# A change to a kernel

A Trainium2 kernel in Tile. Each change is traced through the code before it is run; then its result is given, and at the end why.

## The inputs

From the reference program:

~~~python
D_MODEL = 1024
BATCH = 1
SEQ = 1024
DEPTH = 1
HEAD_DIM = 64
BRANCH_WIDTH = D_MODEL // 2
A_GROUPS = ((128, 1), (512, 4), (2048, 16))
A_HEADS = BRANCH_WIDTH // HEAD_DIM
B_HEADS = BRANCH_WIDTH // HEAD_DIM
B_KV_HEADS = B_HEADS // 4
M_HEADS = 4
M_HEAD_DIM = BRANCH_WIDTH // M_HEADS
N_MEM = 256
GRID_W = 64
ROPE_THETA = 10000.0
Q_BLOCK = 128
NORM_EPS = 1e-6
NEG_INF = -1e30
N_BRANCHES = 3
A_QKV = 3 * len(A_GROUPS) * A_HEADS * HEAD_DIM
B_Q = B_HEADS * HEAD_DIM
B_KV = B_KV_HEADS * HEAD_DIM
M_Q = M_HEADS * M_HEAD_DIM
SPLIT_SIZES = (A_QKV, B_Q, B_KV, B_KV, M_Q, BRANCH_WIDTH, BRANCH_WIDTH, BRANCH_WIDTH, N_BRANCHES * D_MODEL)
IN_WIDTH = A_QKV + B_Q + 2 * B_KV + M_Q + 3 * BRANCH_WIDTH + N_BRANCHES * D_MODEL
kernel_name = 'hybrid_dilated_axial_memory_block'
_drawn_inputs = setup_inputs
def setup_inputs(seed: int = 0) -> dict:
    key = jax.random.key(seed)
    ks = jax.random.split(key, 16)
    nrm = jax.random.normal
    f32 = jnp.float32
    return {
        'x': nrm(ks[0], (BATCH, SEQ, D_MODEL), f32),
        'mem': nrm(ks[1], (BATCH, N_MEM, D_MODEL), f32),
        'g_pre': 1.0 + 0.05 * nrm(ks[2], (DEPTH, D_MODEL), f32),
        'w_in': nrm(ks[3], (DEPTH, D_MODEL, IN_WIDTH), f32) * D_MODEL ** -0.5,
        'b_merge': 0.1 * nrm(ks[4], (DEPTH, N_BRANCHES * D_MODEL), f32),
        'q_norm': 1.0 + 0.05 * nrm(ks[5], (DEPTH, HEAD_DIM), f32),
        'k_norm': 1.0 + 0.05 * nrm(ks[6], (DEPTH, HEAD_DIM), f32),
        'g_mem': 1.0 + 0.05 * nrm(ks[7], (DEPTH, D_MODEL), f32),
        'w_mem_kv': nrm(ks[8], (DEPTH, D_MODEL, 2 * M_Q), f32) * D_MODEL ** -0.5,
        'w_br_a': nrm(ks[9], (DEPTH, BRANCH_WIDTH, D_MODEL), f32) * BRANCH_WIDTH ** -0.5,
        'w_br_b': nrm(ks[10], (DEPTH, BRANCH_WIDTH, D_MODEL), f32) * BRANCH_WIDTH ** -0.5,
        'w_br_m': nrm(ks[11], (DEPTH, BRANCH_WIDTH, D_MODEL), f32) * BRANCH_WIDTH ** -0.5,
        'w_out': nrm(ks[12], (DEPTH, D_MODEL, D_MODEL), f32) * D_MODEL ** -0.5,
        'g_post': 1.0 + 0.05 * nrm(ks[13], (DEPTH, D_MODEL), f32),
    }
def setup_inputs(seed=0):
    import zlib
    import numpy as np
    out = dict(_drawn_inputs(seed))
    spreads = {}
    factors = {'q_norm': 10.486, 'k_norm': 3.782, 'g_mem': 8.0, 'w_br_a': 5.11}
    for name, (base, spread) in spreads.items():
        noise = np.random.default_rng([zlib.crc32(name.encode()), seed]).standard_normal(out[name].shape)
        drawn = base * np.exp(spread * noise) if base else spread * noise
        out[name] = __import__('jax').numpy.asarray(drawn.astype(out[name].dtype))
    for name, factor in factors.items():
        out[name] = (out[name] * factor).astype(out[name].dtype)
    return out
~~~

## The kernel

This version passes the check below. Parts that the changes do not touch are left out, as marked.

~~~python
from contextlib import ExitStack
import numpy as np
import concourse.bass as bass
import concourse.tile as tile
from concourse import mybir
from concourse._compat import with_exitstack
F32 = mybir.dt.float32
R = mybir.dt.float32r
AF = mybir.ActivationFunctionType
OP = mybir.AluOpType
AX = mybir.AxisListType
D = 1024
# ... lines 13 to 25 left out
def block(ctx: ExitStack, tc: tile.TileContext, x, xT, memT, cst, msk, bcst, tabA, gpost,
          wu, wv, wb, wmem, wbr, wout, out):
    nc = tc.nc
    V, A, G, PE = nc.vector, nc.scalar, nc.gpsimd, nc.tensor
# ... lines 30 to 68 left out
    V.tensor_scalar(hbm, hbm, 0.5, None, op0=OP.mult)
    def split(dst_h, dst_l, src):
        A.activation(dst_h, src, AF.Copy)
        V.tensor_tensor(dst_l, src, dst_h.bitcast(F32), op=OP.subtract)
# ... lines 73 to 237 left out
        for T in range(n):
# ... lines 239 to 242 left out
        for T in range(n):
# ... lines 244 to 304 left out
        V.tensor_reduce(ss, t2, axis=AX.X, op=OP.add)
# ... lines 306 to 313 left out
        V.tensor_tensor(t1, t1, t2, op=OP.add)
# ... lines 315 to 403 left out
        for T in range(NT):
# ... lines 405 to 466 left out
        V.tensor_tensor(wl, raw, wh.bitcast(F32), op=OP.subtract)
# ... lines 468 to 636 left out
    with tc.tile_pool(name="ba", bufs=1, reuse_waits="tile") as ba:
# ... lines 638 to 665 left out
        def token_block(k):
# ... lines 667 to 678 left out
            _, at, subs = TOKEN_SLOTS[k]
            parts.setdefault(at, []).extend([scaled(b12, 0), scaled(b11, 0), scaled(b22, 1), scaled(b21, 1)])
            for n, f in zip(subs, (sub(0, b12, b11), sub(2, b22, b12), sub(1, b22, T[0]), sub(3, b21, T[1]))):
                parts.setdefault(n, []).append(f)
        TOKEN_SLOTS = ((1, 2, (2, 3, 3, 4)), (4, 6, (6, 6, 7, 7)), (7, 8, (8, 8, 9, 10)), (10, 12, (12, 12, 13, 13)))
# ... lines 684 to 700 left out
        def b_att():
            st = {}
            at = {}
            def row_max(i, x):
# ... lines 705 to 708 left out
                QH, _ = QQ[T]
# ... lines 710 to 759 left out
            for n in range(128 + LAG_P + 8):
# ... lines 761 to 778 left out
                elif m < 128:
# ... lines 780 to 798 left out
                elif x == 6 and n < 16:
# ... lines 800 to 834 left out
    class Rows:
        def __init__(self, nm):
            self.t = [vb.tile([P, 2, 512], F32, name=f"v{nm}{z}") for z in range(2)]
        def __getitem__(self, at):
            return self.t[at[1] // 2][:, at[1] % 2]
# ... lines 840 to 887 left out
        V.tensor_tensor(r, ps_, z, op=OP.add)
# ... lines 889 to 900 left out
        V.tensor_tensor(dst[j], ps_, vv[j], op=OP.add)
        return []
    OT = {}
    def operand(r, stage):
# ... lines 905 to 912 left out
        elif stage == 1:
# ... lines 914 to 938 left out
    PAIRS = [x for m in range(12) for x in (("rope", m), others[m])] + others[12:]
# ... lines 940 to 1001 left out
    RV, RP, RO, then = {}, {}, {}, []
    def c_add(n, u, t, ps_, z):
        r = RV[n, u, t] = kr(n == last - 1) if n < last else SF[(1 - u) * 2]
        V.tensor_tensor(r, ps_, z, op=OP.add)
    def c_fin(n, u, t, ps_=None, r=None):
        r = RV.pop((n, u, t)) if ps_ is None else r or (kr() if n < last else SF[1])
        src = r if ps_ is None else ps_
        kind, m = PAIRS[n]
        if kind != "rope":
            V.tensor_tensor(r, src, rb[:, half[t]], op=OP.mult)
            if kind == "gate":
                x = kr()
                def tanh_it():
                    A.activation(x, r, AF.Tanh, scale=0.5)
                def gate_it():
                    V.scalar_tensor_tensor(r, x, 1.0, r, op0=OP.add, op1=OP.mult)
                    nc.sync.dma_start(g2d[GATES_P[m][u]][:, half[t]], r)
                    kr_end(r, x)
                then.append([tanh_it, gate_it])
            else:
                j = pairs[m][u]
                def merge_it():
                    A.activation(r, r, AF.Tanh, scale=0.5, bias=hbm[:, j:j + 1])
                    nc.scalar.dma_start(thd[j, :, half[t]], r)
                    kr_end(r)
                then.append([merge_it])
            return
        x = kr()
        if TURNS[m][0]:
            V.tensor_tensor(x, src, tab[0][:, half[t]], op=OP.mult)
            V.tensor_tensor(r, src, tab[1][:, half[t]], op=OP.mult)
        else:
            V.scalar_tensor_tensor(x, src, -0.125, tab[0][:, half[t]], op0=OP.mult, op1=OP.mult)
            V.scalar_tensor_tensor(r, src, -0.125, tab[1][:, half[t]], op0=OP.mult, op1=OP.mult)
        RP[m, t, u] = x, r
# ... lines 1037 to 1064 left out
        V.tensor_tensor(V3[nm], V3[a], V3[b], op=op)
# ... lines 1066 to 1102 left out
    for n in range(28):
# ... lines 1104 to 1121 left out
        for stage in (2, 1, 0):
            r, at = divmod(n - 6 - (0, 2, 3)[stage], 3)
            if at == 0 and 0 <= r < 8:
# ... lines 1125 to 1127 left out
        elif n in (21, 22):
            v3_load(f"A2{n - 20}", vb.tile([P, 1024], F32, name=f"vS1{n - 21}"))
        elif n == 24:
            v3_split("A11")
            kt_load("T3", 0)
        elif n == 25:
            v3_sum("S3", "A11", "A21", OP.subtract, V3["A21"])
        elif n == 26:
# ... lines 1136 to 1150 left out
    def q_sub(nm, a, b):
        def at(x, k):
# ... lines 1153 to 1159 left out
        for k in range(2):
            G.tensor_tensor(at(nm, k), at(a, k), at(b, k), op=OP.subtract)
# ... lines 1162 to 1184 left out
    for n in range(28):
# ... lines 1186 to 1214 left out
        elif n == 15:
# ... lines 1216 to 1228 left out
    last = len(PAIRS) - 1
    BANK = {}
    TOKENS = dict(PRODUCTS)
    def pair_product(n, an):
        more = an in ("S2", "S3", "A22") or an == "S4" and n < last
        c = "X" if an in ("A11", "S2", "S3", "A22") else "Y" if an == "A12" else "W" if an == "S1" or more else "Z"
        if not more:
            BANK[n, c] = pss1()
        ah, al = [z.rearrange("p (k f) -> p k f", k=4) for z in BK[n, an]]
        for k in range(4):
            bh, bl = k_tokens(TOKENS[an], k)
            for q, (a, b) in enumerate(((ah[:, k], bh), (ah[:, k], bl), (al[:, k], bh))):
                PE.matmul(BANK[n, c], a, b, start=k == 0 and q == 0 and not more, stop=k == 3 and q == 2,
# ... lines 1242 to 1289 left out
        V.tensor_tensor(x, QB[c], x, op=OP.add)
    def keep_copy(dst, n):
        A.activation(dst, BANK[n, "X"], AF.Copy)
# ... lines 1293 to 1296 left out
    def op_load(t):
        for k in range(4):
# ... lines 1299 to 1302 left out
            elif t is hi:
# ... lines 1304 to 1359 left out
    def c_late(n):
        c_add(n, 0, 1, BANK[n, "W"], v_)
# ... lines 1362 to 1364 left out
    for n in range(last):
# ... lines 1366 to 1368 left out
        c_add(*((n - 1, 0, 1, BANK[n - 1, "W"], v_) if n else (0, 0, 0, BANK[0, "Y"], P1[0])))
# ... lines 1370 to 1372 left out
        if M <= last:
# ... lines 1374 to 1379 left out
        if two:
# ... lines 1381 to 1384 left out
            c_fin(n - 1, 0, 1)
# ... lines 1386 to 1388 left out
        if one:
            c_fin(n - 1, 1, 1)
            c_fin(n - 1, 0, 1)
        elif two:
# ... lines 1393 to 1402 left out
        elif two:
# ... lines 1404 to 1407 left out
        c_add(n, 1, 1, BANK[n, "W"], y_)
# ... lines 1409 to 1423 left out
        if M <= last:
            k_sum(M, 1)
        if n == last - 1:
            op_load(lo)
        pair_product(N, "A11")
        if not n:
            NX.extend([nq.tile([P, 2, 512], R, name="na"), nq.tile([P, 1, 512], R, name="nb")])
            kr_end(P1[0])
        P1[N] = kr(n == last - 1)
        keep_copy(P1[N], N)
        if not n:
            c_fin(n, 0, 0)
        elif two:
            c_fin(n, 0, 0, P1[n], P1[n])
        if M <= last:
            k_own(M)
        if two:
            c_fin(n - 1, 0, 0, P1[n - 1], P1[n - 1])
        pair_product(n, "A22")
        if n:
            turn_it(n - 1, 1)
        if one:
            q_product("S2")
            q_load("T3")
            if n + 3 <= last:
                k_load(n + 3, 0)
            q_product("S1")
            q_load("T4")
            q_add(n, 1, "X")
        k_block(N, "S3")
        if M <= last:
            k_sum(M, 3)
        if not n:
            q_rows(N)
            q_cross(N)
            for nm in ("T2", "T1"):
                q_load(nm)
        c_fin(n, 1, 0, BANK[n, "X"])
        if one:
            c_fin(n, 1, 1)
        if n == last - 1:
            op_load(hi)
        pair_product(n, "S4")
        turn_it(n, 0)
        if n:
            k_store(n - 1)
    n = last
    pair_product(n, "S2")
    c_late(n - 1)
    q_add(n, 1, "W")
    q_product("S3")
    keep_copy(v_, n)
    k_block(n, "A22")
    q_add(n, 1, "X")
    k_block(n, "S4")
    behind()
    y_load(1)
    y_load(0)
    op_split(lo, 0)
    op_split(lo, 1)
    pair_product(n, "S1")
    q_product("A22")
    q_product("S4")
    q_add(n, 0, "X")
    q_add(n - 1, 1, "W")
    behind()
    c_fin(n - 1, 0, 1)
    op_split(lo, 2)
    op_split(lo, 3)
    qk_first(0)
    th_load(0)
    pair_product(n, "S3")
    keep_copy(y_, n)
    behind()
    for z in range(2):
        c_fin(n - 1 + z, 0, 0, P1[n - 1 + z], P1[n - 1 + z])
    y_split(0, G)
    pair_product(n, "S4")
    behind()
    c_add(n, 1, 1, BANK[n, "W"], y_)
    qk_first(1)
    pair_product(n, "A22")
# ... lines 1506 to 1519 stand in the diff
    close(kpp)
    close(tbp)
    close(vbp)
    end_psum()
    phase_psum("ps_a", s1=2, t=4)
    cbp, cb = pool("cb", "right")
    aap, aa = pool("aa")
    with ExitStack():
        mask = aa.tile([P, 768], F32, name="mask")
        nc.sync.dma_start(mask, msk)
        vfull = aa.tile([P, 8, 2, 64], F32, name="avs")
        rows = aa.tile([64, P], F32, name="rows")
        c3 = aa.tile([P, 3, 2, 2, NT], F32, name="c3")
        pick = aa.tile([96, NT], F32, name="pick")
        each = aa.tile([96, 12], F32, name="each")
        spread = aa.tile([96, 3, 2, 64], R, name="spread")
        parts = aa.tile([P, 2, 48], R, name="parts")
        aa.tile([P, 8], F32, name="pad")
        def pickers(part):
            i96 = ident[0:96, 0:96]
            if part == 0:
                V.tensor_reduce(pick, i96.rearrange("p (x t) -> p t x", t=NT), axis=AX.X, op=OP.add)
                V.tensor_reduce(each, i96.rearrange("p (x t) -> p x t", t=NT), axis=AX.X, op=OP.add)
                V.tensor_tensor(each[:, 0:6], each[:, 0:6], each[:, 6:12], op=OP.add)
                return
            V.tensor_copy(spread.rearrange("p g h q -> p (g h) q"), each[:, 0:6, None].to_broadcast([96, 6, 64]))
        def qk_fetch(p_, g):
            d = OPS[p_, g] = {}
            for j, x in enumerate("qk"):
                d[x] = qk.tile([P, S], F32, name="a" + x, bufs=2)
                nc.sync.dma_start(d[x], qkd[j, p_, g])
        def item(p_, g):
            d, st, raws = {}, {}, {}
            hf = [slice(0, 64), slice(64, 128)]
            n = 64 if g == 2 else 192
            def place(T, h):
                return h ^ (T // 4 if g == 2 else T % 2)
            def sides(T):
                return [not x for x in edges(g, T)]
            def values():
                v = vdr[g, p_]
                if g == 2:
                    vv = v.rearrange("(u r) f -> u r f", r=16)
                    for o in range(2):
                        for h in range(2):
                            nc.sync.dma_start(vfull[hf[h ^ o], 4 * o:4 * o + 4].rearrange("p b z d -> p (b z) d"),
                                              vv[:, 8 * o:8 * o + 8, hf[h]])
                elif g == 0:
                    nc.sync.dma_start(vfull.rearrange("p b h d -> p b (h d)"), v.rearrange("(b q) f -> q b f", q=128))
                else:
                    for e in range(2):
                        nc.sync.dma_start(vfull[:, e:8:2].rearrange("p b h d -> p b (h d)"),
                                          v.rearrange("(u r) f -> u r f", r=4)[128 * e:128 * e + 128])
            def turned_values():
                v = vdr[g, p_]
                vturn = d["vt"] = aa.tile([P, 8, 64], F32, name="avt", bufs=1)
                if g == 0:
                    vb_ = v.rearrange("(b k) f -> k b f", k=64)
                    for y, t0, t1, b0, h in ((0, 1, 8, 1, 1), (0, 2, 7, 3, 0), (1, 0, 7, 2, 1), (1, 1, 6, 4, 0)):
                        m = (t1 - t0 + 1) // 2
                        nc.sync.dma_start(vturn[hf[y], t0:t1:2], vb_[:, b0:b0 + 4 * m - 3:4, hf[h]])
                else:
                    vc = v.rearrange("(u r) f -> u r f", r=4)
                    for y in range(2):
                        nc.sync.dma_start(vturn[hf[y], 1 - y:8 - y:2], vc[64 + 64 * y:128 + 64 * y, :, hf[1]])
            def value_of(T, h, side):
                y = place(T, h)
                vturn = d["vt"]
                if y == side:
                    return vturn[hf[y], T]
                return vfull[hf[y], T + (1 if side else -1), h]
            def scores(b, blocks_first=True):
                if g == 2 and b:
                    return
                if b == 0:
                    d["ops"] = OPS.pop((p_, g))
                    d["sts"] = c3[:, 2] if (p_, g) == (3, 2) else cb.tile([P, 2, 2, NT], F32, name="sts", bufs=2)
                qa, ka = d["ops"]["q"], d["ops"]["k"]
                banks = [pss1(), pss1()]
                strips, blocks = [], []
# ... lines 1600 to 1623 left out
            def soft(T):
# ... lines 1625 to 1628 left out
                for y in range(2):
# ... lines 1630 to 1633 left out
                    fp["last"] = V.tensor_tensor_reduce(src, sv[h], mask[:, m0:m0 + n], 1.0, 3.0e38, OP.add, OP.min, bias)
                    A.activation(src, src, AF.Exp, scale=-1.0, bias=bias, accum_out=sts[:, 1, h, T:T + 1])
                st[T] = pr
            def trans(b):
# ... lines 1638 to 1650 left out
                cols.sort(key=lambda x: len(x[3]))
# ... lines 1652 to 1683 left out
                                PE.matmul(ov[e][hf[h], 128 * i:128 * i + 128], vfull[:, T, h], st[T][:, :, c:c + 64],
                                          start=i == 0, stop=False)
                    for i in range(4):
                        for r in range(2):
                            for e in range(2):
                                T = 2 * i + e
                                if not sides(T)[r]:
                                    continue
                                for y in range(2):
                                    h, c = place(T, y), 128 * i + 64 * r
                                    PE.matmul(ov[e][hf[h], c:c + 64], value_of(T, h, r), st[T][hf[y], r, 320 * e:320 * e + 64],
                                              start=False, stop=i == 3 and (r == 1 or not sides(T)[1]))
                    views = []
                    for e in range(2):
                        if g == 0:
                            dst = og.rearrange("p (i e q) -> p e i q", i=4, e=2)[:, e]
                        else:
                            dst = og.rearrange("p (u r) -> p r u", r=4)[:, :, 128 * e:128 * e + 128]
                        views.append((dst, ov[e].rearrange("p (i q) -> p i q", i=4)))
                for dst, src in views:
                    A.activation(dst, src, AF.Copy)
                st.clear()
            def stats():
                sts = d["sts"]
                tp = pst()
                PE.transpose(tp[0:32, 0, :], sts.rearrange("p h s t -> p (h s t)"), ident)
                sr = cb.tile([32, 128], F32, name="sr", bufs=2)
                if g == 0:
                    A.activation(sr.rearrange("p (b a) -> p b a", b=16), tp[0:32, 0, :].rearrange("p (a b) -> p b a", b=16), AF.Copy)
                elif g == 1:
                    A.activation(sr.rearrange("p (b a) -> p b a", b=4), tp[0:32, 0, :].rearrange("p (a b) -> p b a", b=4), AF.Copy)
                else:
                    A.activation(sr, tp[0:32, 0, :], AF.Copy)
                d["sr"] = sr
            def send():
                sr = d["sr"]
                dst = std[p_, g].rearrange("s h x -> (s h) x")
                if g == 0:
                    for z in range(4):
                        nc.sync.dma_start(dst[z].rearrange("(b t a) -> t b a", b=16, t=8),
                                          sr[8 * z:8 * z + 8].rearrange("p (b a) -> p b a", b=16))
                elif g == 1:
                    for z in range(4):
                        nc.sync.dma_start(dst[z].rearrange("(e t a) -> t e a", e=4, t=8),
                                          sr[8 * z:8 * z + 8].rearrange("p (e a) -> p e a", e=4))
                else:
                    nc.sync.dma_start(dst.rearrange("z (t a) -> (z t) a", t=8), sr)
            return dict(
                key=(p_, g),
                ahead=seq[p_ * 3 + g + 2] if p_ * 3 + g + 2 < len(seq) else None,
                values=values, turned=turned_values, scores=scores, soft=soft, trans=trans, pv=pv, stats=stats, send=send)
        def plan(it, pre, nxt):
            out = []
            def combining(T):
                while todo and T == todo[0][0]:
                    todo.pop(0)[1]()
            def tokens(T):
                n = seq.index(it["key"])
                if (n, T) in ((0, 1), (0, 3)):
                    pickers(T // 2)
                if 1 <= n <= 4 and 4 <= T <= 6:
                    (lambda: b_high(n - 1, lo), lambda: b_high(n - 1, hi), lambda: b_low(n - 1))[T - 4]()
                if n in (1, 2) and T < 2 and (1, n - 1) in sum(GATES_P, ()):
                    b_gate(n - 1, half[T])
                if (n, T) in ((0, 2), (0, 6), (1, 3), (2, 3)):
                    b_load(((0, 2), (0, 6), (1, 3), (2, 3)).index((n, T)))
                if n in (8, 9) and T == 5:
                    dl_load(n - 8)
                if n in (9, 10) and 3 <= T < 6:
                    dl_high(n - 9, half[T - 3]) if T < 5 else dl_low(n - 9)
                if n == 11:
                    if T == 6:
                        DL["g"] = cb.tile([P, S], F32, name="wgt", bufs=2)
                        nc.sync.dma_start(DL["g"], g2d[0, 3])
                    if T in (2, 3):
                        j = T - 2
                        nc.sync.dma_start(rows[32 * j:32 * j + 32], std[3, j].rearrange("s h (t a) -> (s h t) a", t=NT))
            def ready():
                if pre and pre["key"][1] == 2:
                    todo.extend(zip(STEP_T[pre["key"][0] > 0], combine(pre["key"][0], [OG.pop((pre["key"][0], x)) for x in range(3)])))
# ... lines 1764 to 1779 stand in the diff
                if it:
                    it["scores"](b, first)
# ... lines 1782 to 1800 stand in the diff
                    ready()
# ... lines 1802 to 1808 stand in the diff
                combining(T)
                tokens(T)
            for b in range(4):
                out.append((lambda b=b: visit(b), SOFT + 100.0 if it else 0.5 * LAST_PAD))
                if not it:
                    out.append((lambda b=b: shares_3(b), 0.5 * LAST_PAD))
                else:
                    out += [(lambda T=T: rest(T), 0.5 * SOFT + 50.0) for T in (2 * b, 2 * b + 1)]
            return out
        def run(pieces):
            for fn, cost in pieces:
                yield cost
                fn()
        OG = {}
        def combine(p_, ogs):
            c = {}
            wgt = [None] * 3
            E = nc.sync
            def load(g):
                wgt[g] = cb.tile([P, S], F32, name="wgt", bufs=2)
                for h in range(2):
                    E.dma_start(wgt[g][h * 64:h * 64 + 64], wgd[p_, g, h:h + 1].to_broadcast([64, S]))
            def fetch():
                c["t"] = cb.tile([P, 3, 2, 16], F32, name="cpt", bufs=1)
                E.dma_start(c["t"].rearrange("p g s e -> p (g s) e"), std[p_].rearrange("g s h (i e) -> (h i) (g s) e", e=16))
            def shares():
                cpt = c["t"]
                b = pst().rearrange("p a b -> p (a b)")
                mn = b[:, 0:16]
                c["e"] = eg = b[:, 16:64].rearrange("p (g x) -> p g x", g=3)
                c["n"] = b[:, 64:112].rearrange("p (g x) -> p g x", g=3)
                V.tensor_copy(mn, cpt[:, 0, 0])
                for g in (1, 2):
                    V.tensor_tensor(mn, mn, cpt[:, g, 0], op=OP.min)
                V.tensor_tensor(eg, cpt[:, :, 0], mn[:, None, :].to_broadcast([P, 3, 16]), op=OP.subtract)
                A.activation(eg, eg, AF.Exp, scale=-1.0)
            def weights():
                cpt, eg, dn = c["t"], c["e"], c["n"]
                V.tensor_tensor(dn, eg, cpt[:, :, 1], op=OP.mult)
                ds_ = cb.tile([P, 16], F32, name="cds", bufs=2)
                V.tensor_reduce(ds_, dn.rearrange("p g x -> p x g"), axis=AX.X, op=OP.add)
                V.reciprocal(ds_, ds_)
                c["w"] = w = cb.tile([P, 3, 16], F32, name="ceg", bufs=1)
                V.scalar_tensor_tensor(w, eg, 0.5, ds_[:, None, :].to_broadcast([P, 3, 16]), op0=OP.mult, op1=OP.mult)
            def put():
                E.dma_start(wgd[p_].rearrange("g h (i e) -> (h i) g e", e=16), c["w"])
            def weigh(g, add=False):
                wv = wgt[g].rearrange("p (b a) -> p a b", b=16)
                ogv, og0 = [z.rearrange("p (a b) -> p a b", b=16) for z in (ogs[g], ogs[0])]
                if add:
                    G.tensor_tensor(og0, og0, ogv, op=OP.add)
                else:
                    G.tensor_tensor(ogv, ogv, wv, op=OP.mult)
            def gate():
                G.tensor_tensor(ogs[0], ogs[0], c["g"], op=OP.mult)
                DL[p_] = ogs[0]
            def load_gate():
                c["g"] = cb.tile([P, S], F32, name="wgt", bufs=2)
                nc.sync.dma_start(c["g"], g2d[0, p_])
            def store():
                nc.sync.dma_start(od[0, p_], ogs[0])
            return [fetch, shares, weights, put, lambda: [load(0), load(1)], lambda: weigh(0), lambda: weigh(1),
                    lambda: weigh(1, True), lambda: load(2), load_gate, lambda: weigh(2), lambda: weigh(2, True), gate] + [store] * (p_ < 2)
        todo = []
        STEP_T = (5, 1, 2, 3, 3, 6, 7, 0, 0, 3, 3, 4, 6, 3), (5, 1, 2, 3, 3, 6, 7, 0, 0, 3, 5, 6, 7, 3)
        seq = [(p_, g) for p_ in range(4) for g in range(3)]
        items = [item(*x) for x in seq] + [None]
        bop, bo = pool("bo", "right")
        OPER[1] = [[bo.tile([P, S], R, name=f"b{x}{k}") for k in range(4)] for x in "hl"]
        bo.tile([P, 16], F32, name="pad")
        DL = {}
        BG = {}
        def b_load(k):
            nc.sync.dma_start(OPER[1][1][k].bitcast(F32), od[1, k])
            BG[k] = OPER[1][1][k].bitcast(F32)
            if (1, k) in sum(GATES_P, ()):
                BG[k] = hp.tile([P, S], F32, name=f"bg{k}", tag=f"hl{6 + k}")
                nc.sync.dma_start(BG[k], g2d[1, k])
        def b_gate(k, t):
            G.tensor_tensor(BG[k][:, t], BG[k][:, t], OPER[1][1][k][:, t].bitcast(F32), op=OP.mult)
# ... lines 1889 to 1938 left out
        def shares_3(T):
# ... lines 1940 to 1951 left out
            elif T == 1:
# ... lines 1953 to 1963 left out
            elif T == 2:
# ... lines 1965 to 2028 left out
        V.scalar_tensor_tensor(l, src, 0.5, h.bitcast(F32), op0=OP.mult, op1=OP.subtract)
# ... lines 2030 to 2047 left out
    for m in range(16, 24):
# ... lines 2049 to 2054 left out
        elif m > 18:
# ... lines 2056 to 2095 left out
    def row(T, halves=None):
# ... lines 2097 to 2111 left out
    def z_evac(i, j):
# ... lines 2113 to 2117 left out
        elif i == 1:
            add(c11[j], vs[j])
            square(j, 0, c11[j], p)
        elif i == 2:
            add(vs[j], vs[j])
        elif i == 3:
            add(ws[j], vs[j])
        elif i == 4:
# ... lines 2126 to 2128 left out
        elif i == 5:
# ... lines 2130 to 2136 left out
    def z_side(i, k):
# ... lines 2138 to 2143 left out
        elif i == 1:
# ... lines 2145 to 2147 left out
        elif i == 2:
# ... lines 2149 to 2151 left out
        elif i == 3:
# ... lines 2153 to 2157 left out
        elif i == 4:
# ... lines 2159 to 2163 left out
        elif i == 5:
# ... lines 2165 to 2325 left out
~~~

## The check

Each version is built for the chip and then run in the instruction-level simulator with its race detector on. The run must end, and the outputs must be finite and agree with the reference within bounds. A version can fail by a data race, a semaphore race, a deadlock, NaN or inf, wrong values, a read of memory that it has not written, or a refusal by the build. The simulator fills memory that was never written with NaN and refuses most reads of bytes that still belong to an earlier tile. Tile gives a tile its slot at its first write; tiles of one tag take their slots in the order in which the code first writes them, while other ready work may be reordered; a deadlock over slots is found when the kernel is built. The race detector takes semaphore waits and drains, with what follows from them, as order. Queue order serves between TensorE's matmuls and transposes, except in the row-tile case below; on another engine it does not order a compute instruction's write after an earlier compute instruction's read, whatever the distance. It also counts as data races, when nothing orders them, two engines on one PSUM bank and 32-partition quadrant, reads included; two matmuls from different row tiles of one tiling mode into one bank and quadrant; and two Pool instructions in which different Q7 cores both read or both write the same 16 partitions, the cores being counted from each operand's start partition. A wait on an engine's compute instruction covers its earlier compute instructions. Most reads of SBUF or PSUM bytes last written under another tensor's name are refused, padding included.

## Change 1, to the kernel above

~~~diff
--- before.py
+++ after.py
@@ -1506,14 +1506,14 @@
     behind()
     turn_it(n - 1, 1)
     c_late(n)
+    r = RV[last, 0, 1]
+    V.tensor_tensor(r, BANK[last, "Z"], r, op=OP.add)
+    c_fin(last, 0, 1)
+    c_fin(last, 1, 1)
     for k in range(4):
         op_split(hi, k)
     y_split(1, G)
-    r = RV[last, 0, 1]
-    V.tensor_tensor(r, BANK[last, "Z"], r, op=OP.add)
     c_fin(last, 1, 0, BANK[last, "X"])
-    c_fin(last, 0, 1)
-    c_fin(last, 1, 1)
     while then:
         behind()
     close(nqp)
@@ -1764,16 +1764,16 @@
             def visit(b):
                 wide_ = [x is not None and x["key"][1] == 2 for x in (pre, it)]
                 def turning():
-                    if b < 2:
-                        at = [(pre, z) for z in range(2)] if wide_[0] else [(pre, z) for z in (2, 3)] if wide_[1] else [(pre, 2 + b)]
-                        if wide_[0] and not it:
-                            at = [at[1]]
-                        if b and any(wide_):
-                            at = []
+                    if b < 2 and wide_[0]:
+                        at = [(pre, b)] if it else []
+                    elif b < 2 and wide_[1]:
+                        at = [] if b else [(pre, 2), (pre, 3)]
+                    elif b < 2:
+                        at = [(pre, 2 + b)]
                     elif wide_[1]:
-                        at = [(it, 0)] if b == 3 and not nxt else []
+                        at = [] if nxt or b == 2 else [(it, 0), (it, 1)]
                     else:
-                        at = [(it, b - 2)]
+                        at = [(it, b - 2)] if it else []
                     return sum((x["trans"](z) for x, z in at if x), [])
                 first = not it or b == 1 or (b == 2 and it["key"][1] == 0)
                 copies = turning() if first else []
@@ -1782,19 +1782,17 @@
                 for f in copies:
                     f()
                 copies = turning() if not first else []
-                if b == 2 and pre:
+                if b == (2 if it else 0) and pre:
                     pre["pv"]()
-                if b == 1 and pre and it and not wide_[1]:
+                if b == (2 if wide_[1] and nxt else 1) and pre and it:
                     pre["stats"]()
                 if it:
-                    it["soft"](2 * b)
-                    it["soft"](2 * b + 1)
+                    for T in (range(8)[4 * b:4 * b + 4] if not nxt else (2 * b, 2 * b + 1)):
+                        it["soft"](T)
                 for f in copies:
                     f()
                 if not it:
                     return
-                if b == 0 and pre and wide_[1]:
-                    pre["stats"]()
                 if b == 2:
                     it["values"]()
                 if b == 2 and pre:
@@ -1802,7 +1800,7 @@
                 if b == 3 and it["ahead"]:
                     qk_fetch(*it["ahead"])
             def rest(T):
-                if T == 3 and pre:
+                if T == (5 if it["key"][1] == 2 and nxt else 3) and pre:
                     pre["send"]()
                 if T == 5 and it["key"][1] < 2:
                     it["turned"]()
~~~

### Trace

1. The hunks.
 - Hunk 1: moves `V.tensor_tensor(r, BANK[last, "Z"], r, ...)`, `c_fin(last, 0, 1)` and `c_fin(last, 1, 1)` ahead of `op_split(hi, k)` and `y_split(1, G)`; touches bank Z, the RV rows, `then`, and kr calls.
 - Hunk 2: rewrites the `turning()` schedule; touches pst banks and the probability tiles in `st`.
 - Hunk 3: moves `pv` of the drain plan from b == 2 to b == 0, moves `stats`, and groups the last item's softs by four.
 - Hunk 4: moves `send` to T == 5 for a wide item that has a successor.

2. Hunk 1, the source of r. `c_late(n)` with n = last calls `c_add(n, 0, 1, BANK[n, "W"], v_)`; its first line gives `SF[(1 - u) * 2]` = SF[2] and stores it in `RV[last, 0, 1]`. The moved line reads that key directly after. `v_` was written by `keep_copy(v_, n)` earlier. The row exists.

3. Is bank Z finished when read? In `pair_product`, for an == "S4" and n == last, `more` is False and c falls through to "Z", so a fresh bank is taken with start at k == 0 and stop at k == 3. That call, `pair_product(n, "S4")`, stands before `pair_product(n, "A22")`, which goes to "X". The read of Z therefore follows its last matmul in program order, and Tile supplies the wait. X is a different bank, so PE still running A22 cannot collide with this read.

4. Does `c_fin(last, 1, 1)` have its row? `c_add(n, 1, 1, BANK[n, "W"], y_)` ran before A22 and stored SF[0]. `c_fin(last, 1, 0, BANK[last, "X"])` takes SF[1], since n is not below last. SF[0], SF[1] and SF[2] are three different entries, so the new order overwrites none through these calls.

5. Could kr run out, or `then` go wrong? If the last pair is a gate, each `c_fin` takes one `kr()`. Three were taken with no `behind()` between them before, and three now. The closures go in as (0,1), (1,1), (1,0) instead of (1,0), (0,1), (1,1); each carries its own r, x, u and t, and `while then: behind()` empties the list. Their DMAs write different halves or rows. The bodies of `op_split`, `y_split` and `kr` are left out; whatever tiles they use, the moved accesses are traced by Tile. No suspicion remains on printed lines.

6. Hunk 2, run by cases. An item is wide when g == 2; the sequence is g = 0, 1, 2 repeated.
 - it g=0, pre None: b<2 gives (None, 2+b), filtered by `if x`; b=2,3 give (it,0), (it,1).
 - it g=1, pre g=0: (pre,2), (pre,3), then (it,0), (it,1).
 - it g=2 with nxt, pre g=1: b=0 gives (pre,2), (pre,3); b=1,2,3 give nothing.
 - it g=0, pre g=2: b=0 gives (pre,0), b=1 gives (pre,1), then (it,0), (it,1).
 - it = item 11, no nxt: b=0 (pre,2), (pre,3); b=3 (it,0), (it,1).
 - it None, pre = item 11: nothing at any b.
 Every part is transposed exactly once. Wide items have parts 0 and 1 only, as the old lists did.

7. Does `pv` follow all its parts? For pre g=2 under g=0, part 1 runs at b=1, where `first` is True, so its copies run in that visit; `pv` runs at b=2. For item 11, both parts run at b=3, their copies after the now empty soft loop, and `pv` runs in the drain visit b=0. The test `b == (2 if it else 0)` holds there once, so `pv` runs once and `st.clear()` cannot strip a later part. Its `vfull` was loaded by `values()` at item 11's b == 2, after item 10's `pv` in the same visit. Closed.

8. Do the transposes read softs that exist? For item 11, `range(8)[4 * b:4 * b + 4]` gives 0-3 at b=0, 4-7 at b=1, and nothing at b=2 and 3. All eight precede b=3. Part 0 in the old code was transposed at b=3 before soft(6) and soft(7) were traced, so it uses none of those two. Are the scores there? `if g == 2 and b: return` means all wide scores come from b=0, before the softs in that visit. So soft(2), soft(3) at b=0 have their data.

9. Can the probability tiles deadlock? In item 11, b=0, the transposes of (pre,2) and (pre,3) are traced before the four softs, so item 10's last tiles are already consumed. Softs 4-7 at b=1 hold no more tiles than other wide items, which keep theirs until the next item. In the g=0 item after a wide one, part 1 stays pending while soft(0), soft(1) are written. Could those wait on slots only part 1 frees? The tag and count in lines 1625-1628 are left out. Part 1's transposes depend on the wide softs and a pst bank, not on the new softs; printed lines show no cycle back, so they may go ahead.

10. The two score banks: `phase_psum("ps_a", s1=2, t=4)`. Item 11's two score banks are held until soft(7). Now soft(7) is traced at b=1, ahead of item 10's `pv` at b=2, so a later need for s1 banks waits on softs already traced. That loosens the chain. In the drain, `pv` comes before `shares_3(0)`; the accumulators are copied out by `A.activation(dst, src, AF.Copy)` within `pv`, so they release without help from `shares_3`, whose body is left out.

11. pst use. Two wide parts with deferred copies in one visit, as at item 11's b=3, is the load the old b=0 visit after a wide item put on the same four banks. `stats` takes one pst and copies it to `sr` at once. The `shares` bank lives from T=1 to T=2 of a g=1 item, where the turning list is the same as before.

12. Hunks 3 and 4, stats against send. Non-wide it: stats at b=1, send in `rest(3)`, which follows visit(1). Wide with nxt: stats at b=2, send in `rest(5)`, after visit(2). Item 11: stats at b=1, send at T=3. `d["sr"]` is always set first. `sts` has bufs=2: pre and it hold two, and the third is first written in the next item's soft, after pre's stats. No slot cycle.

13. Does any reader of `std` come ahead of its send? `fetch` for branch p runs at T=5 of the following g=0 item, where send is at T=3; the g=1 statistics, now sent at T=5 of the wide item, are a whole item earlier. The `rows` load of std[3,1] occurs in `tokens(3)` of item 11; there `nxt` is None, so send stays at T=3, and `rest` calls send before `tokens`. This is the tight place, and `(5 if it["key"][1] == 2 and nxt else 3)` closes it. Item 11's own statistics live in `c3[:, 2]`; its stats and send were never called and still are not.

14. Weighing. No moved read precedes its writer, every part and statistic still happens once, and no new operand or engine appears. The riskiest new access is item 11's transposition of both parts at b=3 followed by `pv` in the drain's first visit; the soft range finishing at b=1 closes it. A remainder of doubt lies in slot counts in left-out lines. The forecast is that the version passes.

Verdict before the run: it passes the check (chance of passing: 84 in 100).

### Result

The version passed the check.

## Why change 1 passed

A near version produced NaN or inf:

~~~text
NonfiniteError: std_106 has 4096 nan elements, 100%
~~~

From that version to this one:

~~~diff
--- before.py
+++ after.py
@@ -1785,5 +1785,5 @@
                 if b == (2 if it else 0) and pre:
                     pre["pv"]()
-                if b == (2 if wide_[1] else 1) and pre and it:
+                if b == (2 if wide_[1] and nxt else 1) and pre and it:
                     pre["stats"]()
                 if it:
@@ -1801,5 +1801,5 @@
                     qk_fetch(*it["ahead"])
             def rest(T):
-                if T == (5 if it["key"][1] == 2 else 3) and pre:
+                if T == (5 if it["key"][1] == 2 and nxt else 3) and pre:
                     pre["send"]()
                 if T == 5 and it["key"][1] < 2:
~~~

The tightest place is item 11, (3, 2). In `tokens`, at T = 2 and 3, it loads `std[3, j]` into `rows`. The second load reads `std[3, 1]`, which item 10's `send` writes during item 11.

`if T == (5 if it["key"][1] == 2 and nxt else 3) and pre:` keeps this send at T = 3, because item 11's successor is None. `rest` calls it before `tokens(T)`. The matching `and nxt` on `stats` keeps that call at b = 1, so `sr` exists before the send.

The near version lacked both `and nxt` terms. Its item 11 ran stats at b = 2 and the send at T = 5, two steps after the load at T = 3. The load therefore read DRAM not yet written, which the simulator fills with NaN.

The message fits. One `std[p_, g]` holds 32 rows of 128, or 4096 elements, and all are NaN. That `std_106` is `std[3, 1]` is likely; the message does not index it.

The deciding rule comes from the code and the check: a read traced before its write gets no dependency on that write. Earlier wide items can send at T = 5, since `fetch` for their branch runs at T = 5 of the next item.

On a chip. No chip run of this version is shown, and a pass in the simulator leaves that open.

The trace in hindsight. Step 13 decided it: it named the `rows` load of `std[3, 1]` at T = 3 of item 11 and the line that keeps the send ahead of it. Step 14 nevertheless ranked the transposition of item 11 and the drain's `pv` as riskiest; the near run failed at step 13's place instead. 

Steps 5, 9 and 10 leaned on left-out lines: the bodies of `kr` and `op_split`, the probability tile's tag and count, and how long the score banks are held. The pass settles the doubts about slots and deadlock for this build.

To carry over. When a store to DRAM is moved later in an unrolled schedule, check every load of that tensor in the last item separately, because its consumer may run earlier than the one in the regular items.
